# A change to a kernel

A Trainium2 kernel in raw Bass. Each change is traced through the code before it is run; then its result is given, and at the end why.

## The inputs

From the reference program:

~~~python
D_MODEL = 1024
BATCH = 1
SEQ = 1024
DEPTH = 1
CHUNK = 64
HEAD_DIM = 64
PLE_DIM = 256
EPS = 1e-6
A_HEADS = 8
A_KV_HEADS = 2
A_GROUP = A_HEADS // A_KV_HEADS
A_WINDOW = 128
A_BAND_CHUNKS = A_WINDOW // CHUNK
A_WIDTH = A_HEADS * HEAD_DIM
A_QKV = (A_HEADS + 2 * A_KV_HEADS) * HEAD_DIM
B_HEADS = 16
B_HEAD_DIM = 64
B_WIDTH = B_HEADS * B_HEAD_DIM
B_GROUPS = 2
B_STATE = 128
B_CONV = 4
B_XBC = B_WIDTH + 2 * B_GROUPS * B_STATE
B_IN = B_WIDTH + B_XBC + B_HEADS
C_HEADS = 8
C_WIDTH = C_HEADS * HEAD_DIM
C_LEFT_CHUNKS = 8
C_BAND_CHUNKS = C_LEFT_CHUNKS + 1
C_REL_FUTURE = CHUNK - 1
C_REL_PAST = 256
C_REL_SIZE = C_REL_FUTURE + C_REL_PAST + 1
C_QKV = 3 * C_WIDTH
MIX_WIDTH = A_WIDTH + B_WIDTH + C_WIDTH
IN_WIDTH = A_QKV + B_IN + C_QKV
PEER_HEADS = 8
PEER_KEYS = 128
PEER_EXPERTS = PEER_KEYS * PEER_KEYS
PEER_KEY_DIM = 256
PEER_TOPK = 16
PEER_TOKEN_BLOCK = 128
kernel_name = "hybrid_stream_swa_ssd_chunkrel_peer"
~~~

The reference program's inputs, by name, type and shape:

~~~text
x: float32 [1, 1024, 1024]
p: float32 [1, 1, 1024, 256]
mix_norm: float32 [1, 1024]
w_in: float32 [1, 1024, 4880]
a_q_norm: float32 [1, 64]
a_k_norm: float32 [1, 64]
a_sinks: float32 [1, 8]
a_out_norm: float32 [1, 512]
b_conv_w: float32 [1, 4, 1536]
b_conv_b: float32 [1, 1536]
b_dt_bias: float32 [1, 16]
b_a_log: float32 [1, 16]
b_d: float32 [1, 16]
b_out_norm: float32 [1, 1024]
c_q_norm: float32 [1, 64]
c_k_norm: float32 [1, 64]
c_rel_bias: float32 [1, 8, 320]
c_out_norm: float32 [1, 512]
w_out: float32 [1, 2048, 1024]
ffn_norm: float32 [1, 1024]
peer_w_query: float32 [1, 1024, 2048]
peer_sub_keys: float32 [1, 8, 2, 128, 128]
peer_u: float32 [1, 16384, 1024]
peer_v: float32 [1, 16384, 1024]
ple_norm: float32 [1, 1024]
ple_w_gate: float32 [1, 1024, 1024]
ple_w_proj: float32 [1, 256, 1024]
~~~

## The kernel

This version passes the check below. Parts that the changes do not touch are left out, as marked.

~~~python
from contextlib import ExitStack
import numpy as np
import concourse.bass as bass
from concourse import mybir
F32 = mybir.dt.float32
U32 = mybir.dt.uint32
ALU = mybir.AluOpType
ACT = mybir.ActivationFunctionType
AX = mybir.AxisListType
P = 128
SEQ, D = 1024, 1024
TILES = SEQ // P
# ... lines 13 to 16 left out
A_HEADS, A_KV = 8, 2
A_WIDTH, A_QKV = 512, 768
A_PAIRS = A_HEADS // 2
# ... lines 20 to 30 left out
PH, PK, PKD, TOPK = 8, 128, 256, 16
KK = PH * TOPK
GT = 2
GROUPS = TILES // GT
NG = GT * P
RW, UNIT, WCH = 3, 512, 4
RU, RV, Q = 7, 9, 4
STEPS = P // Q
MORE_U, MORE_V = 4, 4
KEPT = 2
GROW_U, GROW_V = 735, 693
# ... lines 42 to 44 left out
SEG_PARTS = 4
# ... lines 46 to 48 left out
LAST = TILES - 1
QUERY_UNITS = 4
LATER = dict(PE=0, ACT=0, DVE=0, SP=0)
PROJECTED = ("aq", "ck", "cq", "cv")
U_AKV, U_P, U_X, U_Z, U_O, U_Q, UNITS = 0, 1, 9, 15, 19, 27, 35
CONSTS = dict(mix_gain=DCH, out_gain=16, ple_gain=DCH, qk_gain=4, sink=A_HEADS, rows=3 * B_HEADS, taps=XCH * B_CONV, conv_bias=XCH,
# ... lines 55 to 62 left out
def blend(*lists):
    at = [((i + 0.5) / len(steps), n, i) for n, steps in enumerate(lists) for i in range(len(steps))]
    return [lists[n][i] for _, n, i in sorted(at)]
def half_of(half):
    return slice(half * 512, (half + 1) * 512)
def tiles_of(g):
    return range(g * GT, g * GT + GT)
def c_items(g, half):
    return [(half * 4 + i, t) for i in range(4) for t in tiles_of(g)]
def c_keys(t):
    return range(max(0, t - C_BAND + 1), t + 1)
def c_units(g, half):
    units = [[]]
    for n, (_, t) in enumerate(c_items(g, half)):
        for k in c_keys(t):
            if len(units[-1]) == 4 or (units[-1] and n - units[-1][0][0] > 1):
                units.append([])
            units[-1].append((n, k))
    return units
def a_steps(g):
    pairs = [(t, p) for t in tiles_of(g) for p in range(A_PAIRS)]
    out = [("a_s", *pairs[0]), ("a_s", *pairs[1]), ("a_t", *pairs[0])]
# ... lines 85 to 90 stand in the diff
        if i + 1 < len(pairs):
            out.append(("a_t", *pairs[i + 1]))
    return out
def project(g, unit):
    return [("p", g, unit, half) for half in range(2)]
def projected_steps(g):
# ... lines 97 to 105 stand in the diff
        items, units = c_items(g, half), c_units(g, half)
        out += [("c_s", g, half, 0), ("c_s", g, half, 1)]
        ahead = 2
        for u, parts in enumerate(units):
            out.append(("c_u", g, half, u))
            for n, k in parts:
                if k == items[n][1] and ahead < len(items):
                    out.append(("c_s", g, half, ahead))
                    ahead += 1
            if u:
                out.append(("c_v", g, half, u - 1))
# ... lines 117 to 127 stand in the diff
def scan_steps(t):
    halves = lambda kind: [(kind, t, c) for c in range(B_GROUPS)]
    sums = [("b_seg", t)] if t < GT else [("b_seg", t, i) for i in range(SEG_PARTS)]
    return sums + halves("b_turn") + [("b_cb", t)] + halves("b_off") + halves("b_diag") + halves("b_state")
def o_order(g):
    if g:
        return [(c, part) for c in range(2) for part in range(4)]
    return [(c, first + i) for first in (0, 2) for c in range(2) for i in range(2)]
def o_steps(g):
    return [("o", g, c, part) for c, part in o_order(g)]
def query_steps(g, units):
    out = []
    for u in units:
        out += project(g, f"q{u}")
# ... lines 142 to 149 stand in the diff
    first, second = (scan_steps(t) for t in tiles_of(g))
    gates = [("z_gate", t) for t in tiles_of(g)]
    turned = [[("y_t", "b", t, half) for half in range(2)] for t in tiles_of(g)]
    mixed = [("y_t", which, t, 0) for which in "ac" for t in tiles_of(g)]
    if g == 0:
        beside = blend([[step] for step in c[2:]], [silu + z[1:2], first[:1] + z[2:3]])
        out += bias + c[:2] + z[:1] + [step for steps in beside for step in steps] + [("y_n", g)] + z[3:] + mixed
        out += first[1:4] + second[:1] + first[4:6] + o[:1] + first[6:] + [("z_silu", g)] + gates[:1]
        out += second[1:4] + [("b_n", 0, 1)] + second[4:6] + o[1:2] + second[6:] + gates[1:] + [("b_n", 1, 1)]
# ... lines 159 to 161 left out
        out += turned[0] + turned[1] + o + [("n2", g * GT, GT)]
    if g == 0:
        return out
    return out + [("n2_t", t, half) for t in tiles_of(g) for half in range(2)] + [("hold", g * GT)]
def first_queries():
    turned, product = ([[(kind, t, half) for half in range(2)] for t in tiles_of(0)] for kind in ("n2_t", "p1"))
    keyed = [[("q_t", t, 0), ("q_s", t, 0)] for t in tiles_of(0)]
    return turned[0] + [("n2", 1, 1)] + product[0] + turned[1] + keyed[0] + product[1] + keyed[1]
def through_hbm(t):
# ... lines 171 to 177 stand in the diff
    t, h, s = n // KK, n // TOPK % PH, n % TOPK
    out = [("slot", n)]
    k = n // TOPK + 2
    if 2 <= k < TILES * PH and 2 <= s <= 12 and s % 2 == 0:
# ... lines 182 to 188 stand in the diff
    if t < LAST and h == 6 and s == 8 and through_hbm(t + 1):
        out.append(("un_in", t + 1))
    if n < SEQ and n % PART == PART - 1:
        out.append(("gelu", n // PART))
    if t < LAST and h == PH - 1 and s == TOPK - 1:
        out.append(("un", t + 1))
    if PART < n <= SEQ + 1 and n % PART == 1:
        out.append(("weigh", n // PART - 1))
    done = n - P - BEHIND
    if done % P == 0 and done >= 0:
        out.append(("add", done // P))
    row = n + 3 - BEHIND
    if 0 <= row < SEQ and row % (EDGE * Q) == 0:
        out.append(("spread", row // (EDGE * Q)))
# ... lines 203 to 219 left out
def beside_slots():
    todo = {}
    def put(n, step):
        todo.setdefault(n, []).append(step)
# ... lines 224 to 226 left out
    for g, (begin, end) in zip(range(1, GROUPS), FRONT_SPANS):
        steps = front_steps(g) + query_steps(g, range(QUERY_UNITS))
        cost = np.cumsum([PACE.get(st[0], 0.2) for st in steps])
        n, first, last = begin, slot_time(begin), slot_time(end)
# ... lines 231 to 235 left out
    for m in range(TILES * PARTS):
# ... lines 237 to 244 left out
def whole_program(later):
    out, todo = before_slots(), beside_slots()
    for n in range(SLOTS):
        out += slot_steps(n) + todo.get(n - later, [])
# ... lines 249 to 256 left out
class Bank:
    def __init__(self, place, before, waits, begin, done):
        self.place, self.n, self.waits, self.begin, self.done = place, before, waits, begin, done
class BankPlan:
    def __init__(self):
        self.filled, self.copied, self.banks, self.used = {}, {}, {}, {}
        self.last, self.held, self.turn = {}, {}, 0
    def take(self, key, pool, width, copies, counted=True, hold=False):
        free = [b for b in pool if b not in self.held.values()]
        places = [(b,) for b in free] if width == 1 else [(b, b + 1) for b in free if b % 2 == 0 and b + 1 in free]
        place = min(places, key=lambda banks: (max(self.used.get(b, -1) for b in banks), banks))
        name = "b" + "".join(str(b) for b in place)
        waits = sorted({self.last[b] for b in place if b in self.last})
        begin = self.copied.get(name, 0)
        self.banks[key] = Bank(name, self.filled.get(name, 0), waits, begin, begin + copies)
        self.filled[name] = self.filled.get(name, 0) + counted
        self.copied[name] = begin + copies
        self.turn += 1
        for b in place:
            self.last[b] = (name, begin + copies)
            self.used[b] = self.turn
            if hold:
                self.held[key, b] = b
    def release(self, key):
        for held in [h for h in self.held if h[0] == key]:
            self.turn += 1
            self.used[self.held.pop(held)] = self.turn
def plan_banks():
    plan = BankPlan()
    copies_of = dict(akv=3, aq=2, ck=2, cq=2, cv=1)
    singles = dict(n1_t=1, a_k=GT, a_turn=1, c_turn=1, a_t=1, c_u=1, x=3, z=1, dt=1, b_turn=2, b_cb=2, b_off=1, b_diag=1,
# ... lines 288 to 293 left out
    for n, step in order:
        kind, *at = step
        vacated = vacated or step == ("n1", 1) or kind == "p1"
# ... lines 297 to 303 left out
        elif kind == "p":
            g, unit, half = at
            for lt in range(GT):
                if half == 0 or unit == "akv":
                    plan.take(("p", g, unit, lt), pool, 1, copies_of.get(unit, 1), hold=True)
# ... lines 309 to 311 left out
        elif kind == "zh":
            g, u, half = at
            for t in tiles_of(g):
                if half == 0:
                    plan.take(("z", t, u), pool, 1, 1, hold=True)
            for t in tiles_of(g):
# ... lines 318 to 327 left out
        elif kind in ("a_s", "c_s"):
            plan.take(step, pool, 2, 2 if kind == "a_s" else 1)
        elif kind == "b_seg" and at[0] >= GT:
            plan.take(step, pool, 1, 1)
        elif kind == "cs":
            plan.take(step, pool, 1, 4 if at[0] else 5)
        elif kind == "a_v" and at[1] == 0:
            plan.take(("a_out", at[0]), pool, 1, 1, counted=False, hold=True)
        elif kind == "a_o":
            plan.release(("a_out", at[0]))
        elif kind == "c_v" and at[2] == 0:
# ... lines 339 to 341 left out
        elif kind in ("g_mm", "g_ple") and at[1] == 0:
            plan.take((kind, at[0]), pool, 2, 1, hold=(kind == "g_ple" and at[0] == LAST))
        elif kind in singles:
            t = at[1] if kind == "y_t" else at[0]
            plan.take(step, pool, 1, 4 if kind in ("n1_t", "y_t", "g_t") and by_scalar(kind, t) else singles[kind])
# ... lines 347 to 353 left out
class Trunk:
    def __init__(self, nc, ctx, io):
# ... lines 356 to 359 left out
        self.bank = plan.banks
        program = whole_program(0)
        self.sq_no = {at: n for n, at in enumerate((g, unit, lt) for g in range(GROUPS) for unit in ("akv", "aq", "ck", "cq") for lt in range(GT))}
        self.pv_no = ordinals(program, "a_v", "c_v")
        self.root_no = ordinals(program, "root")
        self.half_no = {st: n for n, st in enumerate(st for st in program if (st[0] == "p" and st[3] == 0) or st == ("p1", GT - 1, 0) or (st[0] == "o" and st[3] < 3) or (st[0] == "zh" and st[3] == 0))}
        self.ps = ctx.enter_context(nc.psum_tensor("ps", [P, 8, 512], F32))
# ... lines 367 to 394 left out
        self.cs = sb("cs", [P, HB])
# ... lines 396 to 462 left out
        self.rs = sb("rs", [P, TILES])
        self.spread = sb("spread", [P, 32 + 2 * EDGE * Q * 32])
        self.wT = sb("wT", [P, PART])
        self.scores = sb("scores", [P, 2, PH, 2 * PK])
# ... lines 467 to 488 left out
        self.after = dram("after", (SEQ, D))
# ... lines 490 to 496 left out
        for g in range(GROUPS):
            t = g * GT + GT - 1
            ends = ([("p", g, "akv", 1)] + [("p", g, unit, half) for unit in PROJECTED for half in range(2)]
                    + [("x", g, 2 * j + 1) for j in range(6)] + [("zh", g, u, half) if g else ("z", t, u) for u in range(2) for half in range(2)]
                    + o_steps(g) + [("p", g, f"q{u}", half) if g or u else ("p1", GT - 1, half) for u in range(QUERY_UNITS) for half in range(2)])
            for i, step in enumerate(ends):
                self.block_end.setdefault(step, []).append(g * UNITS + i)
        sem = lambda name: ctx.enter_context(nc.semaphore(name))
        used = sorted({b.place for b in self.bank.values()})
        self.filled = {p: sem(f"filled_{p}") for p in used}
# ... lines 507 to 514 left out
        (self.consts_in, self.row_in, self.tile_here, self.tile_held, self.h_out, self.scores_taken, self.consts_made, self.a_dist, self.ext_made,
# ... lines 516 to 519 left out
         self.raw_full, self.conv_full, self.silu_full, self.dt_soft, self.dt_exp, self.dt_done, self.dtA_full, self.tables_full,
# ... lines 521 to 524 left out
         self.stored) = (sem(name) for name in (
# ... lines 526 to 530 left out
            "raw_full conv_full silu_full dt_soft dt_exp dt_done dtA_full tables_full "
# ... lines 532 to 536 left out
    def const_parts(self):
        at, parts = 0, []
        for n in CONSTS.values():
            parts.append(self.consts[:, at:at + n])
            at += n
        return parts
    def u_slot(self, n):
        if n < GROW_U:
            return self.u_ring[:, n % RU, :], self.u_in[n % RU], n // RU * 16 + 16
        turn, slot = divmod(n - GROW_U, RU + MORE_U)
        if slot < MORE_U:
            return self.u_more[slot], self.u_in[RU + slot], turn * 16 + 16
        return self.u_ring[:, slot - MORE_U, :], self.u_in[slot - MORE_U], (GROW_U // RU + turn) * 16 + 16
# ... lines 550 to 566 left out
    def v_slot(self, n):
        if n < GROW_V:
            return self.v_ring[:, n % RV, :], self.v_in[n % RV], n // RV * 16 + 16
        turn, slot = divmod(n - GROW_V, RV + MORE_V)
        if slot < MORE_V:
            return self.v_more[:, slot, :], self.v_in[RV + slot], turn * 16 + 16
        return self.v_ring[:, slot - MORE_V, :], self.v_in[slot - MORE_V], (GROW_V // RV + turn) * 16 + 16
def sync_program(nc, sp, k, io):
# ... lines 575 to 578 left out
    def filled(key):
        b = k.bank[key]
        sp.wait_ge(k.filled[b.place], b.n + 1)
# ... lines 582 to 602 left out
    def begin():
# ... lines 604 to 626 left out
        for lt in range(GT):
# ... lines 628 to 631 left out
    def keep_tiles(g):
        for t in filter(through_hbm, tiles_of(g)):
            sp.wait_ge(k.un_full, t + 1)
            sp.dma_start(rows(k.stream, t), k.h_of(t)).then_inc(k.h_out, 16)
        if g + 1 < GROUPS:
            for lt in range(GT):
                filled(("o", g, 1, lt))
            for t in tiles_of(g + 1):
# ... lines 640 to 652 left out
        for lt in range(GT):
# ... lines 654 to 670 left out
        for half in range(2):
            sp.wait_ge(k.g_done, t + 1 + half)
            sp.dma_start(rows(k.out, t)[:, half_of(half)], k.hg[:, t % 2, half_of(half)]).then_inc(k.stored, 16)
    begin()
    for step in whole_program(LATER["SP"]):
        kind, *at = step
        if step == ("p", 0, "aq", 1):
            keep_bias_rows()
        elif step == ("p", 0, "ck", 1):
# ... lines 680 to 682 left out
        elif kind == "c_bias":
            g, i = at
            copied(("a_s", g * GT + GT - 1, A_PAIRS - 1))
            sp.wait_ge(k.skew_cut, 16 * 2 * C_HEADS)
            load_c_bias(g, i)
        elif kind == "c_s":
# ... lines 689 to 693 left out
        elif step == ("cs", 0):
# ... lines 695 to 714 left out
        for u in k.block_end.get(step, ()):
            if u + RW < GROUPS * UNITS:
                load_block(u + RW)
    sp.wait_ge(k.stored, 16 * (TILES + 1))
# ... lines 719 to 739 left out
        for lt in range(GT):
# ... lines 741 to 752 left out
        row, here, _ = k.u_slot(n)
# ... lines 754 to 765 left out
        row, here, _ = k.v_slot(n)
# ... lines 767 to 774 left out
def scalar_program(nc, act, k):
    chain = Chain(act, k.act_link)
    act_fn = nc.scalar.activation
    def filled(key):
        b = k.bank[key]
        act.wait_ge(k.filled[b.place], b.n + 1)
        return b, k.place[b.place], k.copied[b.place]
# ... lines 782 to 784 left out
    def root(mean, width):
        return act_fn(mean, mean, ACT.Sqrt, bias=k.eps[:, 0:1], scale=1.0 / width)
    def n1(g):
        if g >= 2:
            act.wait_ge(k.tile_held, g - 1)
            act.wait_ge(k.h_out, 16 * (g - 1))
        if g == 0:
            chain.link(act_fn(k.ms[:, 0:1], k.eps[:], ACT.Sqrt, bias=k.eps[:, 0:1], scale=1.0))
        for lt in range(GT):
            act.wait_ge(k.x_here[lt], 16 * (g + 1))
# ... lines 795 to 800 stand in the diff
    def a_bias(g):
        if g == 0:
            act.wait_ge(k.a_dist, 2)
        else:
            b = k.bank["q_s", g * GT - 1, QUERY_UNITS - 1]
            act.wait_ge(k.filled[b.place], b.n + 1)
        act.wait_ge(k.xn_full, GT * (g + 1))
        for i in range(A_HEADS):
            slope = float(np.float32(2.0 ** (-8.0 * (i + 1) / A_HEADS)))
# ... lines 810 to 815 left out
    def project(g, unit, half):
        if half == 0:
            return
        for lt, t in enumerate(tiles_of(g)):
            _, ps, copied_ = filled(("p", g, unit, lt))
            if unit == "akv":
# ... lines 822 to 824 left out
            elif unit == "aq":
# ... lines 826 to 830 left out
            elif unit in ("ck", "cq"):
# ... lines 832 to 839 left out
    def head_roots(g, kind):
        last = k.sq_no[g, "aq" if kind == "a" else kind, GT - 1]
        act.wait_ge(k.sq_sum, last + 1)
        at, n = dict(a=(0, 20), ck=(20, 16), cq=(36, 16))[kind]
        root(k.hm[:, at:at + n], HD).then_inc(k.rooted, 1)
    def gains():
        act.wait_ge(k.qk_ready, 2)
    def a_k(g):
        if g == 0:
            gains()
        _, ps, copied_ = filled(("a_k", g))
        for lt, t in enumerate(tiles_of(g)):
            act_fn(k.kT_a[:, t % 3, :], ps[:, lt * P:(lt + 1) * P], ACT.Copy, scale=k.qk_gain[:, 1:2]).then_inc(copied_, 1)
    def a_turn(t):
        _, ps, copied_ = filled(("a_turn", t))
        lt = t % GT
        act_fn(k.qT_a[:, :, lt * P:(lt + 1) * P], ps.rearrange("p (a n) -> p a n", n=P), ACT.Copy, scale=k.qk_gain[:, 0:1]).then_inc(copied_, 1)
    def c_turn(t, kind):
        _, ps, copied_ = filled(("c_turn", t, kind))
        lt = t % GT
        dst, gain = ((k.kT_c[:, :, t % 6, :], k.qk_gain[:, 3:4]) if kind == "ck" else
                     (k.qT_c[:, :, lt * P:(lt + 1) * P], k.qk_gain[:, 2:3]))
        act_fn(dst, ps.rearrange("p (a n) -> p a n", n=P), ACT.Copy, scale=gain).then_inc(copied_, 1)
    def a_s(t, p):
        o, lt = t * A_PAIRS + p, t % GT
        n = min(t + 1, 2) * P
        copied(("a_s", t, p))
        for side in range(2):
            i = p + 4 * side
            part = k.a_logits[:, o % 2, side, 0:n]
            act_fn(part, part, ACT.Exp, bias=k.a_neg[:, lt, i:i + 1], scale=-1.0, accum_out=k.a_sum[:, lt, i:i + 1]).then_inc(k.a_p_full, 1)
# ... lines 871 to 877 stand in the diff
    def c_s(g, half, n):
        i, t = c_items(g, half)[n]
        o, lt = (g * 2 + half) * 8 + n, t % GT
        copied(("c_s", g, half, n))
        part = k.c_logits[:, o % 2, 0:len(c_keys(t)) * P]
        act_fn(part, part, ACT.Exp, bias=k.c_neg[:, lt, i:i + 1], scale=-1.0, accum_out=k.c_sum[:, lt, i:i + 1]).then_inc(k.c_p_full, 1)
    def x_copy(g, c):
        _, ps, copied_ = filled(("x", g, c))
        o = g * XCH + c
# ... lines 887 to 901 left out
    def dt_soft(g):
# ... lines 903 to 905 left out
        act.wait_ge(k.dt_soft, g + 1)
        chain.link(act_fn(k.soft[:, 1, :], k.soft[:, 1, :], ACT.Exp, scale=-1.0))
        act_fn(k.soft[:, 1, :], k.soft[:, 1, :], ACT.Ln, bias=1.0).then_inc(k.dt_exp, 1)
    def cs(g):
        b, ps, copied_ = filled(("cs", g))
        n = GT * B_HEADS
        act_fn(k.cs[:], ps[:, 0:n], ACT.Copy).then_inc(copied_, 1)
# ... lines 913 to 919 left out
        _, ps, copied_ = filled(("z", t, u))
        act_fn(k.z_of(t // GT)[:, t % GT, u * UNIT:(u + 1) * UNIT], ps, ACT.Copy).then_inc(copied_, 1)
    def y_n(g):
# ... lines 923 to 929 left out
        root(k.ms[:, 2:6], 512).then_inc(k.yn_root, 1)
# ... lines 931 to 933 left out
    def b_seg_part(t, i):
        g, lt = divmod(t, GT)
        b, ps, copied_ = filled(("b_seg", t, i))
        if i == 0 and lt == 0:
            act.wait_ge(k.pv_done, k.pv_no["c_v", g, 1, len(c_units(g, 1)) - 1] + 1)
# ... lines 939 to 941 left out
        for j in range(heads):
            hd = i * heads + j
            at = lt * B_HEADS + hd
            last = act_fn(k.seg[:, hd, :], ps[:, j * P:(j + 1) * P], ACT.Relu, bias=k.cs[:, at:at + 1], scale=-1.0)
# ... lines 946 to 949 left out
    def b_seg(t):
        act.wait_ge(k.seg1_in if t else k.seg0_in, 16)
        lt, seg = t % GT, k.seg_of(t)
        for hd in range(B_HEADS):
            at = lt * B_HEADS + hd
            last = act_fn(seg[:, hd, :], seg[:, hd, :], ACT.Relu, bias=k.cs[:, at:at + 1], scale=-1.0)
# ... lines 956 to 960 left out
            cols = slice(j * HD, (j + 1) * HD)
            last = act_fn(dst[:, cols], ps[:, cols], ACT.Copy, scale=table[:, at + j:at + j + 1])
        return last
    def b_turn(t, c):
        b, ps, copied_ = filled(("b_turn", t, c))
        copied(("y_t", "b", t - GT, 1))
        act.wait_ge(copied_, b.begin + 1)
        scale_heads(k.y_b[:, t % GT, c * B_HALF:(c + 1) * B_HALF], ps, k.rows[:, 2, :], c * 8).then_inc(copied_, 1)
    def b_off(t, c):
        _, ps, copied_ = filled(("b_off", t, c))
        scale_heads(k.xend[:, c * B_HALF:(c + 1) * B_HALF], ps, k.from_start, t % GT * B_HEADS + c * 8).then_inc(copied_, 1)
    def b_cb(t):
        _, ps, copied_ = filled(("b_cb", t))
        act_fn(k.bnat, ps[:, 0:2 * P], ACT.Copy).then_inc(copied_, 1)
    def z_silu(g):
        for t in tiles_of(g):
            for u in range(2):
                copied(("z", t, u))
        act_fn(k.z_of(g), k.z_of(g), ACT.Silu).then_inc(k.z_full, 1)
    def b_n(t, n):
        act.wait_ge(k.gated, t + n)
        if t >= GT:
            act.wait_ge(k.bn_full, t)
        at = 6 + t % GT
        for i in range(n):
            lt = t % GT + i
            chain.link(act_fn(k.z_of(t // GT)[:, lt, :], k.y_b[:, lt, :], ACT.Square, accum_out=k.ms[:, at + i:at + i + 1]))
        root(k.ms[:, at:at + n], B_WIDTH).then_inc(k.bn_root, 1)
# ... lines 989 to 992 left out
    def n2(t, n):
        g = t // GT
        for lt in range(t % GT, t % GT + n):
# ... lines 996 to 998 left out
        root(k.rs[:, t:t + n], D).then_inc(k.n2_root, 1)
# ... lines 1000 to 1004 left out
        _, ps, copied_ = filled(("n2_t", t, half))
        lt = t % GT
        act_fn(k.uT[:, 4 * half:4 * half + 4, lt * P:(lt + 1) * P], ps.rearrange("p (c n) -> p c n", n=P), ACT.Copy).then_inc(copied_, 1)
    def q_t(t, u):
        _, ps, copied_ = filled(("q_t", t, u))
        act_fn(k.qT[:, t % GT, :], ps, ACT.Copy).then_inc(copied_, 1)
    def q_s(t, u):
        _, ps, copied_ = filled(("q_s", t, u))
        if t >= 2:
            act.wait_ge(k.scores_taken, (t - 2) * PH + 2 * u + 2)
# ... lines 1015 to 1025 left out
        _, ps, copied_ = filled(("w_turn", m))
        act_fn(k.wT[:], ps[:, 0:PART], ACT.Copy).then_inc(copied_, 1)
    def rows_of_values(m):
        _, ps, copied_ = filled(("rows", m))
# ... lines 1030 to 1034 left out
        _, ps, copied_ = filled(key)
        for c in range(4):
            act_fn(dst[:, c, :], ps[:, c * P:(c + 1) * P], ACT.Copy, scale=gains[:, c:c + 1]).then_inc(copied_, 1)
    def n1_t(t, half):
        four = slice(4 * half, 4 * half + 4)
        copy_scaled(("n1_t", t, half), k.uT[:, four, t % GT * P:(t % GT + 1) * P], k.mix_gain[:, four])
    def y_t(which, t, half):
        at = dict(a=0, b=4 + 4 * half, c=12)[which]
# ... lines 1043 to 1057 left out
    def g_root(t):
# ... lines 1059 to 1062 left out
        else:
            act.wait_ge(k.sum_full, TILES + 1)
# ... lines 1065 to 1067 left out
        root(k.g_ms[:, 0:1], D).then_inc(k.g_root, 1)
    def g_p(t):
        _, ps, copied_ = filled(("g_p", t))
        act_fn(k.p_T, ps[:, 0:PLE].rearrange("p (c n) -> p c n", n=P), ACT.Copy).then_inc(copied_, 1)
    def g_sig(t):
        b, ps, copied_ = filled(("g_mm", t))
        act.wait_ge(k.g_rs, t + 1)
        if t:
            act.wait_ge(k.g_done, t)
        if t < LAST:
            act_fn(k.gate, ps, ACT.Sigmoid, scale=k.g_ms[:, 0:1]).then_inc(copied_, 1)
            return
        for half in range(2):
            act.wait_ge(k.filled[b.place], b.n + 1 + half)
            act_fn(k.gate[:, half_of(half)], ps[:, half_of(half)], ACT.Sigmoid, scale=k.g_ms[:, 0:1]).then_inc(copied_, 1)
    act.wait_ge(k.consts_made, 6)
    for step in whole_program(LATER["ACT"]):
# ... lines 1085 to 1090 stand in the diff
        elif kind == "p":
            project(*at)
        elif kind == "root":
            head_roots(*at)
        elif kind == "a_k":
            a_k(*at)
        elif kind == "a_turn":
            a_turn(*at)
        elif kind == "c_turn":
            c_turn(*at)
        elif kind == "a_s":
# ... lines 1102 to 1109 stand in the diff
            copy_turned(step, k.pv_no["c_v", at[0], at[1], at[2]], len(c_units(at[0], at[1])[at[2]]))
        elif kind == "x":
            x_copy(*at)
        elif kind == "x_silu":
            x_silu(*at)
        elif kind == "dt_soft":
            dt_soft(*at)
        elif kind == "cs":
            cs(*at)
        elif kind == "z":
            z(*at)
        elif kind == "zh":
            g, u, half = at
            if half:
                for t in tiles_of(g):
# ... lines 1125 to 1133 left out
        elif kind == "b_cb":
            b_cb(*at)
# ... lines 1136 to 1153 left out
        elif kind == "n1_t" and by_scalar("n1_t", at[0]):
            n1_t(*at)
# ... lines 1156 to 1171 left out
def vector_program(nc, dve, k):
# ... lines 1173 to 1178 left out
    def filled(key):
        b = k.bank[key]
        dve.wait_ge(k.filled[b.place], b.n + 1)
        return b, k.place[b.place], k.copied[b.place]
# ... lines 1183 to 1210 left out
    def n1_t(t, half):
        if t == 0 and half == 0:
            dve.wait_ge(k.consts_in, 16)
        _, ps, copied_ = filled(("n1_t", t, half))
        lt = t % GT
        tt(k.uT[:, 4 * half:4 * half + 4, lt * P:(lt + 1) * P], ps.rearrange("p (c n) -> p c n", n=P),
           k.mix_gain[:, 4 * half:4 * half + 4].unsqueeze(2).broadcast_to([P, 4, P]), ALU.mult).then_inc(copied_, 1)
    def square_sums(g, unit):
        for lt in range(GT):
            b = k.bank["p", g, unit, lt]
            at, n = dict(akv=(lt * 10 + 8, 2), aq=(lt * 10, 8), ck=(20 + lt * 8, 8), cq=(36 + lt * 8, 8))[unit]
            dve.wait_ge(k.copied[b.place], b.begin + 1)
            o = k.sq_no[g, unit, lt]
            nc.vector.tensor_reduce(k.hm[:, at:at + n], heads(k.sq[:, o % 2, 0:n * HD]), axis=AX.X, op=ALU.add).then_inc(k.sq_sum, 1)
    def head_roots(g, kind):
        dve.wait_ge(k.rooted, k.root_no["root", g, kind] + 1)
        at, n = dict(a=(0, 20), ck=(20, 16), cq=(36, 16))[kind]
        chain.link(nc.vector.reciprocal(k.hm[:, at:at + n], k.hm[:, at:at + n]))
        for lt in range(GT):
            if kind == "a":
                for unit in ("akv", "aq"):
# ... lines 1232 to 1241 left out
    def a_s(t, p):
        _, ps, copied_ = filled(("a_s", t, p))
        o, (g, lt) = t * A_PAIRS + p, divmod(t, GT)
        if o == 0:
            dve.wait_ge(k.ext_out, 32)
            dve.wait_ge(k.sink_turned, 1)
        if lt == 0 and p == 0:
            dve.wait_ge(k.a_bias_full, A_HEADS * (g + 1))
        n = min(t + 1, 2) * P
        for side in range(2):
            i = p + 4 * side
# ... lines 1253 to 1263 stand in the diff
        chain.link(tt(total, total, k.a_sink[:, lt, :], ALU.add))
        chain.link(nc.vector.reciprocal(total, total))
        dve.wait_ge(k.pv_done, k.pv_no["a_v", t, A_PAIRS - 1] + 1)
        b = k.bank["a_out", t]
        tt(heads(k.y_a[:, lt, :]), heads(k.place[b.place]), spread_heads(total, A_HEADS), ALU.mult).then_inc(k.copied[b.place], 1)
    def far_bias(g, i):
        copied(("a_s", g * GT + GT - 1, A_PAIRS - 1))
        far = k.c_bias[:, i, 0:C_FAR]
        chain.link(nc.vector.memset(far, 0.0))
        nc.vector.memset(far[CHUNK:P, 0:CHUNK], -NEG).then_inc(k.far_made, 1)
    def c_s(g, half, no):
        _, ps, copied_ = filled(("c_s", g, half, no))
# ... lines 1276 to 1278 left out
        o, lt, n = (g * 2 + half) * 8 + no, t % GT, len(c_keys(t)) * P
# ... lines 1280 to 1283 left out
    def c_o(g, half):
# ... lines 1285 to 1287 left out
        dve.wait_ge(k.pv_done, k.pv_no["c_v", g, half, len(c_units(g, half)) - 1] + 1)
        b = k.bank["c_out", g, half]
        for lt in range(GT):
# ... lines 1291 to 1299 left out
            if j < B_CONV - 2:
                chain.link(ins)
        ins.then_inc(k.conv_full, 1)
    def dt(g):
        _, ps, copied_ = filled(("dt", g))
        if g == 0:
            dve.wait_ge(k.consts_in, 16)
        tt(by_tile(k.soft[:, 0, :]), by_tile(ps[:, 0:GT * B_HEADS]), row_of(0), ALU.add).then_inc(copied_, 1)
    def dt_soft(g):
# ... lines 1309 to 1314 stand in the diff
        if g == 0:
            dve.wait_ge(k.rows_ready, 1)
        if g >= 2:
            filled(("b_seg", g * GT - 1, SEG_PARTS - 1))
        stt(by_tile(k.dtA[:]), by_tile(k.dt[:]), -1.0, row_of(1), ALU.mult, ALU.mult).then_inc(k.dtA_full, 1)
    def cs(g):
        b, ps, copied_ = filled(("cs", g))
        n = GT * B_HEADS
        dve.wait_ge(copied_, b.begin + (3 if g else 4))
        tt(k.to_end[:], ps[:, 2 * P:2 * P + n], k.cs[:], ALU.subtract).then_inc(copied_, 1)
    def of_heads(table, t, c):
        at = t % GT * B_HEADS + c * 8
        return spread_heads(table[:, at:at + 8], 8)
    def b_turn(t, c):
        _, ps, copied_ = filled(("b_turn", t, c))
        cols = slice(c * B_HALF, (c + 1) * B_HALF)
        tt(heads(k.xdt[:, cols]), heads(ps), of_heads(k.dt, t, c), ALU.mult).then_inc(copied_, 1)
# ... lines 1332 to 1339 stand in the diff
        b, ps, copied_ = filled(("b_off", t, c))
        if c == 0:
            dve.wait_ge(k.tables_full, g + 1)
        cols = slice(c * B_HALF, (c + 1) * B_HALF)
        if t < GT:
            tt(heads(k.xend[:, cols]), heads(ps), of_heads(k.from_start, t, c), ALU.mult).then_inc(copied_, 1)
        tt(heads(k.state[:, cols]), heads(k.state[:, cols]), of_heads(k.whole, t, c), ALU.mult).then_inc(k.state_full, 1)
        if c == 0:
            dve.wait_ge(k.seg_exp, t + 1)
            copied(("b_cb", t))
# ... lines 1350 to 1358 left out
        _, ps, copied_ = filled(("b_diag", t, c))
# ... lines 1360 to 1362 left out
        _, ps, copied_ = filled(("b_state", t, c))
# ... lines 1364 to 1372 left out
    def y_t(which, t, half):
        _, ps, copied_ = filled(("y_t", which, t, half))
        lt = t % GT
        at = dict(a=0, b=4 + 4 * half, c=12)[which]
# ... lines 1377 to 1379 left out
        _, ps, copied_ = filled(("o", g, c, lt))
# ... lines 1381 to 1391 left out
        for lt in range(t % GT, t % GT + n):
# ... lines 1393 to 1395 left out
        for lt in range(t % GT, t % GT + n):
# ... lines 1397 to 1403 left out
    def top(kk, step):
        if step < 2:
            t, head = divmod(kk, PH)
# ... lines 1407 to 1435 left out
        else:
            par, at = kk // PH % 2, kk % PH * TOPK
            if kk >= 2 * PH:
                b = k.bank["rows", (kk - 2 * PH) // 2]
                dve.wait_ge(k.filled[b.place], b.n + 1)
                _, here, count = k.u_slot((kk - 2 * PH + 1) * TOPK - 1)
# ... lines 1442 to 1445 left out
    def g_norm(kk):
        dve.wait_ge(k.gexp_full, kk + 1)
        chain.link(nc.vector.reciprocal(k.gsum[:], k.gsum[:]))
        at = kk % PH * TOPK
        ts(k.gates[:, kk // PH % 2, at:at + TOPK], k.gexp[:], k.gsum[:, 0:1], None, ALU.mult).then_inc(k.gates_full, 1)
# ... lines 1451 to 1490 left out
        for half in range(2):
# ... lines 1492 to 1494 left out
        _, ps, copied_ = filled(("g_t", t, half))
        tt(k.fT[:, half * 4:half * 4 + 4, :], ps.rearrange("p (c n) -> p c n", n=P),
           k.ple_gain[:, half * 4:half * 4 + 4].unsqueeze(2).broadcast_to([P, 4, P]), ALU.mult).then_inc(copied_, 1)
    def g_out(t):
        b, ps, copied_ = filled(("g_ple", t))
        if t == LAST:
            mixed = k.bank["g_mm", t]
            for half in range(2):
                cols = half_of(half)
                dve.wait_ge(k.copied[mixed.place], mixed.begin + 1 + half)
                tt(k.gate[:, cols], ps[:, cols], k.gate[:, cols], ALU.mult).then_inc(copied_, 1)
                dve.wait_ge(copied_, b.begin + 1 + half)
                tt(k.hg[:, t % 2, cols], k.hg[:, t % 2, cols], k.gate[:, cols], ALU.add).then_inc(k.g_done, 1)
            return
        copied(("g_mm", t))
        tt(k.gate, ps, k.gate, ALU.mult).then_inc(copied_, 1)
        dve.wait_ge(copied_, b.done)
# ... lines 1512 to 1518 stand in the diff
                make_a_bias()
        elif kind == "n1_t" and not by_scalar("n1_t", at[0]):
            n1_t(*at)
        elif kind == "p_sum":
            square_sums(*at)
            if step == ("p_sum", 0, "akv"):
# ... lines 1525 to 1534 stand in the diff
            far_bias(*at)
        elif kind == "c_s":
            c_s(*at)
        elif kind == "c_o":
# ... lines 1539 to 1548 stand in the diff
            inverse(k.yn_root, at[0] + 1, k.ms[:, 2:6], k.yn_rs)
        elif kind == "b_turn":
            b_turn(*at)
        elif kind == "b_cb":
            b_cb(*at)
        elif kind == "b_off":
            b_off(*at)
        elif kind == "b_diag":
            b_diag(*at)
# ... lines 1558 to 1588 left out
def tensor_program(nc, pe, k):
    mm, turn = nc.tensor.matmul, nc.tensor.transpose
# ... lines 1591 to 1609 left out
    def n1_t(t, half):
        pe.wait_ge(k.xn_full, t + 1)
        ps, filled = open_(("n1_t", t, half))
        for c in range(4):
            at = (4 * half + c) * P
            last = turn(ps[:, c * P:(c + 1) * P], k.xn[:, t % GT, at:at + P], ident)
        last.then_inc(filled, 1)
    def project(g, unit, half):
        if unit == "akv":
            for t in tiles_of(g):
                for part in range(2):
                    copied(("n1_t", t, part))
            w = block(g, U_AKV)
            for lt, t in enumerate(tiles_of(g)):
# ... lines 1624 to 1628 left out
        if unit == "q0" and half == 0:
            for t in tiles_of(g):
# ... lines 1631 to 1636 left out
        for lt, t in enumerate(tiles_of(g)):
# ... lines 1638 to 1658 left out
    def a_k(g):
        pe.wait_ge(k.hn_full, hn_count(g, "a"))
        ps, filled = open_(("a_k", g))
        for lt in range(GT):
            last = turn(ps[:, lt * P:(lt + 1) * P], k.kn_a[:, lt, :], ident)
        last.then_inc(filled, 1)
    def hn_count(g, kind):
        return g * 4 * GT + dict(a=2 * GT, ck=3 * GT, cq=4 * GT)[kind]
    def a_turn(t):
        ps, filled = open_(("a_turn", t))
        for a in range(A_PAIRS):
            last = turn(ps[:, a * P:(a + 1) * P], k.qn_a[:, t % GT, a].rearrange("p s d -> p (s d)"), ident)
        last.then_inc(filled, 1)
    def c_turn(t, kind):
        pe.wait_ge(k.hn_full, hn_count(t // GT, kind))
        ps, filled = open_(("c_turn", t, kind))
        cn = k.cn[:, "kq".index(kind[1]), t % GT, :]
        for a in range(4):
            last = turn(ps[:, a * P:(a + 1) * P], cn[:, a * P:(a + 1) * P], ident)
# ... lines 1678 to 1680 left out
    def a_s(t, p):
        copied(("a_turn", t))
        copied(("a_k", t // GT))
        ps, filled = open_(("a_s", t, p))
# ... lines 1685 to 1690 left out
    def a_t(t, p):
        o = t * A_PAIRS + p
        pe.wait_ge(k.a_p_full, 2 * (o + 1))
        ps, filled = open_(("a_t", t, p))
        n = len(a_keys(t))
        for side in range(2):
            for j in range(n):
                at = (side * n + j) * P
                last = turn(ps[:, at:at + P], k.a_logits[:, o % 2, side, j * P:(j + 1) * P], ident)
        last.then_inc(filled, 1)
    def a_v(t, p):
        copied(("a_t", t, p))
        ps, _ = open_(("a_out", t)) if p == 0 else again(("a_out", t))
        no, n = k.pv_no["a_v", t, p], len(a_keys(t))
# ... lines 1705 to 1710 left out
    def y_t(which, t, half):
# ... lines 1712 to 1718 left out
        ps, filled = open_(("y_t", which, t, half))
        for c in range(4):
            last = turn(ps[:, c * P:(c + 1) * P], src[:, c * P:(c + 1) * P], ident)
        last.then_inc(filled, 1)
    def c_s(g, half, no):
        i, t = c_items(g, half)[no]
        copied(("c_turn", t, "cq"))
        copied(("c_turn", t, "ck"))
        ps, filled = open_(("c_s", g, half, no))
# ... lines 1728 to 1731 left out
    def c_u(g, half, u):
# ... lines 1733 to 1735 left out
        ps, filled = open_(("c_u", g, half, u))
        for j, (n, kt) in enumerate(parts):
            at = (kt - c_keys(items[n][1])[0]) * P
            last = turn(ps[:, j * P:(j + 1) * P], k.c_logits[:, (first + n) % 2, at:at + P], ident)
        last.then_inc(filled, 1)
    def c_v(g, half, u):
        parts, items = c_units(g, half)[u], c_items(g, half)
        copied(("c_u", g, half, u))
# ... lines 1744 to 1746 left out
        ps, _ = again(("c_out", g, half)) if u else open_(("c_out", g, half))
        no = k.pv_no["c_v", g, half, u]
# ... lines 1749 to 1756 left out
        ps, filled = open_(("x", g, c))
# ... lines 1758 to 1763 left out
        ps, filled = open_(("dt", g))
        for lt in range(GT):
# ... lines 1766 to 1769 left out
    def cs(g):
        pe.wait_ge(k.dtA_full, g + 1)
        ps, filled = open_(("cs", g))
# ... lines 1773 to 1778 left out
        ps, filled = open_(("b_seg", t, i))
# ... lines 1780 to 1784 left out
    def b_turn(t, c):
        pe.wait_ge(k.silu_full, t // GT + 1)
        ps, filled = open_(("b_turn", t, c))
        for j in range(4):
            last = turn(ps[:, j * P:(j + 1) * P], k.xbc[:, 4 * c + j, cols(t)], ident)
        last.then_inc(filled, 1)
    def b_cb(t):
        ps, filled = open_(("b_cb", t))
        for c in range(B_GROUPS):
            turn(ps[:, c * P:(c + 1) * P], k.xbc[:, 8 + c, cols(t)], ident)
# ... lines 1795 to 1804 left out
        ps, filled = open_(("b_off", t, c))
# ... lines 1806 to 1808 left out
        ps, filled = open_(("b_diag", t, c))
# ... lines 1810 to 1813 left out
    def b_state(t, c):
        pe.wait_ge(k.xend_full, t * B_GROUPS + c + 1)
        copied(("b_cb", t))
        ps, filled = open_(("b_state", t, c))
# ... lines 1818 to 1820 left out
        ps, filled = open_(("z", t, u))
# ... lines 1822 to 1824 left out
    def z_half(g, u, half):
        w = block(g, U_Z + 2 * u + half)
        for t in tiles_of(g):
# ... lines 1828 to 1834 left out
    def o(g, c, part):
        w = block(g, U_O + o_order(g).index((c, part)))
        if c == 0:
            for t in tiles_of(g):
                copied(("y_t", *(("a", t, 0), ("c", t, 0), ("b", t, 0), ("b", t, 1))[part]))
        for lt, t in enumerate(tiles_of(g)):
# ... lines 1841 to 1847 left out
    def n2_t(t, half):
        pe.wait_ge(k.un_full, t + 1)
        ps, filled = open_(("n2_t", t, half))
        for c in range(4):
            at = (4 * half + c) * P
            last = turn(ps[:, c * P:(c + 1) * P], k.un[:, t % GT, at:at + P], ident)
        last.then_inc(filled, 1)
    def q_t(t, u):
        copied(("p", t // GT, f"q{u}", t % GT))
        ps, filled = open_(("q_t", t, u))
        for j in range(4):
            last = turn(ps[:, j * P:(j + 1) * P], k.q[:, t % GT, j * P:(j + 1) * P], ident)
# ... lines 1860 to 1863 left out
        ps, filled = open_(("q_s", t, u))
# ... lines 1865 to 1874 left out
        ps, filled = open_(("rows", m))
# ... lines 1876 to 1878 left out
        ps, filled = open_(("w_turn", m))
# ... lines 1880 to 1892 left out
        for half in range(2):
# ... lines 1894 to 1899 left out
    def g_p(t):
        pe.wait_ge(k.p_in, t * 16 + 16)
        ps, filled = open_(("g_p", t))
        for c in range(PLE // P):
            last = turn(ps[:, c * P:(c + 1) * P], k.p_tok[:, c * P:(c + 1) * P], ident)
        last.then_inc(filled, 1)
    def g_t(t, half):
# ... lines 1907 to 1910 left out
        else:
            pe.wait_ge(k.sum_full, TILES + half)
        ps, filled = open_(("g_t", t, half))
        for c in range(4):
            at = (half * 4 + c) * P
            last = turn(ps[:, c * P:(c + 1) * P], k.sum_of(t)[:, at:at + P], ident)
# ... lines 1917 to 1922 left out
        ps, filled = again(("g_mm", t))
# ... lines 1924 to 1934 left out
        ps, filled = again(("g_ple", t))
# ... lines 1936 to 1941 left out
    for step in whole_program(LATER["PE"]):
        kind, *at = step
        if kind == "n1_t":
            n1_t(*at)
# ... lines 1946 to 1949 left out
        elif kind == "a_k":
            a_k(*at)
        elif kind == "a_turn":
            a_turn(*at)
        elif kind == "c_turn":
            c_turn(*at)
        elif kind == "a_s":
            a_s(*at)
        elif kind == "a_t":
            a_t(*at)
        elif kind == "a_v":
            a_v(*at)
        elif kind == "y_t":
            y_t(*at)
        elif kind == "c_s":
            c_s(*at)
        elif kind == "c_u":
            c_u(*at)
        elif kind == "c_v":
            c_v(*at)
# ... lines 1970 to 1973 left out
        elif kind == "cs":
            cs(*at)
# ... lines 1976 to 1979 left out
        elif kind == "b_cb":
            b_cb(*at)
# ... lines 1982 to 2042 left out
    for at in [0, c0 + C_WIDTH, c0, c0 + 2 * C_WIDTH]:
# ... lines 2044 to 2052 left out
def constants(of, dt_weights):
# ... lines 2054 to 2058 left out
    parts += [twice(of(name)) for name in ("a_q_norm", "a_k_norm", "c_q_norm", "c_k_norm")] + [repeated(of("a_sinks"))]
    parts += [repeated(of(name)) for name in ("b_dt_bias", "b_a_log", "b_d")] + [taps, by_channel(of("b_conv_b")), dt_weights]
    return np.ascontiguousarray(np.concatenate(parts, axis=1))
def kernel(**inputs):
# ... lines 2063 to 2069 left out
    arrays["keys_turned"] = np.ascontiguousarray(of("peer_sub_keys").reshape(2 * PH, PK, P).transpose(2, 0, 1).reshape(P, -1))
# ... lines 2071 to 2075 left out
~~~

## The check

Each version is built for the chip and then run in the instruction-level simulator with its race detector on. The run must end, and the outputs must be finite and agree with the reference within bounds. A version can fail by a data race, a semaphore race, a deadlock, NaN or inf, wrong values, a read of memory that it has not written, or a refusal by the build. The simulator fills memory that was never written with NaN and refuses most reads of bytes that still belong to an earlier tile. The race detector takes semaphore waits and drains, with what follows from them, as order. Queue order serves between TensorE's matmuls and transposes, except in the row-tile case below; on another engine it does not order a compute instruction's write after an earlier compute instruction's read, whatever the distance. It also counts as data races, when nothing orders them, two engines on one PSUM bank and 32-partition quadrant, reads included; two matmuls from different row tiles of one tiling mode into one bank and quadrant; and two Pool instructions in which different Q7 cores both read or both write the same 16 partitions, the cores being counted from each operand's start partition. A wait on an engine's compute instruction covers its earlier compute instructions. Most reads of SBUF or PSUM bytes last written under another tensor's name are refused, padding included.

## Change 1, to the kernel above

~~~diff
--- before.py
+++ after.py
@@ -85,6 +85,8 @@
     for i, (t, p) in enumerate(pairs):
         if i + 2 < len(pairs):
             out.append(("a_s", *pairs[i + 2]))
+        if p == A_PAIRS - 1:
+            out.append(("a_e", t))
         out.append(("a_v", t, p))
         if p == A_PAIRS - 1:
             out.append(("a_o", t))
@@ -97,9 +99,14 @@
     turn = lambda kind: [("c_turn", t, kind) for t in tiles_of(g)]
     (aq0, aq1), (ck0, ck1), (cq0, cq1), (cv0, cv1) = (project(g, unit) for unit in PROJECTED)
     sums = lambda unit: ("p_sum", g, unit)
-    return ([("p", g, "akv", 1), aq0, sums("akv"), aq1, ck0, sums("aq"), ("root", g, "a"), ck1] + [("a_k", g)]
-            + [("a_turn", t) for t in tiles_of(g)] + [sums("ck"), ("root", g, "ck"), cq0, cq1] + turn("ck")
-            + [cv0, sums("cq"), ("root", g, "cq"), cv1] + turn("cq"))
+    norm = lambda kind: ("hnorm", g, kind)
+    if g:
+        return ([("p", g, "akv", 1), aq0, sums("akv"), aq1, ck0, sums("aq"), ("root", g, "a"), ck1, norm("a"), sums("ck"), ("root", g, "ck"), cq0]
+                + [("a_k", g)] + [("a_turn", t) for t in tiles_of(g)] + [norm("ck"), cq1] + turn("ck")
+                + [cv0, sums("cq"), ("root", g, "cq"), cv1, norm("cq")])
+    return ([("p", g, "akv", 1), aq0, sums("akv"), aq1, ck0, sums("aq"), ("root", g, "a"), norm("a"), ck1] + [("a_k", g)]
+            + [("a_turn", t) for t in tiles_of(g)] + [sums("ck"), ("root", g, "ck"), norm("ck"), cq0, cq1] + turn("ck")
+            + [cv0, sums("cq"), ("root", g, "cq"), norm("cq"), cv1] + turn("cq"))
 def c_steps(g):
     out = []
     for half in range(2):
@@ -117,11 +124,11 @@
         out += [("c_v", g, half, len(units) - 1), ("c_o", g, half)]
     return out
 def x_steps(g):
-    out = [("dt", g), ("dt_soft", g)]
+    between = {0: [("dt_soft", g)], 1: [("dt_end", g)], 3: [("cs", g)]} if g else {1: [("cs", g)]}
+    out = [("dt", g)] if g else [("dt", g), ("dt_soft", g), ("dt_end", g)]
     for c in range(XCH):
         out.append(("x", g, c))
-        if c == 1:
-            out.append(("cs", g))
+        out += between.get(c, [])
         if c:
             out.append(("x_conv", g, c - 1))
     return out + [("x_conv", g, XCH - 1)]
@@ -142,8 +149,11 @@
         out += [(st, t, u) for st in ("q_t", "q_s") for t in tiles_of(g)]
     return out
 def front_steps(g):
-    out = [("n1", g)] + [("n1_t", t, half) for t in tiles_of(g) for half in range(2)]
-    out += projected_steps(g) + blend(a_steps(g), x_steps(g))
+    out = [("n1", g), ("n1_r", g)] + [("n1_t", t, half) for t in tiles_of(g) for half in range(2)]
+    a = a_steps(g)
+    if g:
+        a = a[:3] + [("c_turn", t, "cq") for t in tiles_of(g)] + a[3:]
+    out += projected_steps(g) + blend(a, x_steps(g))
     silu, bias = [("x_silu", g)], [("c_bias", g, 0), ("c_bias", g, 1)]
     c, o = c_steps(g), o_steps(g)
     z = [("zh", g, u, half) for u in range(2) for half in range(2)] if g else [("z", t, u) for u in range(2) for t in tiles_of(g)]
@@ -171,7 +181,7 @@
     return t >= GT and t % GT > 0
 def norm_no(t):
     return t if t < GT else GT - 1 + t // GT
-PACE = dict(n1=9.0, n1_t=1.2, p=4.7, a_k=0.7, a_turn=1.2, c_turn=1.2, a_s=0.9, a_t=1.2, a_v=0.9, c_s=1.2, c_u=1.2, c_v=0.9, x=3.7,
+PACE = dict(n1=5.0, n1_r=4.5, n1_t=1.2, p=4.7, a_k=0.7, a_turn=1.2, c_turn=1.2, a_s=0.9, a_t=1.2, a_v=0.9, c_s=1.2, c_u=1.2, c_v=0.9, x=3.7,
             dt=1.8, cs=0.4, z=4.7, zh=4.7, y_n=9.0, b_seg=1.4, b_turn=1.2, b_cb=1.0, b_off=4.0, b_diag=3.5, b_state=0.6, y_t=1.2, b_n=12.0, o=4.7, n2=10.0,
             n2_t=1.2, q_t=1.2, q_s=1.2)
 def slot_steps(n):
@@ -182,7 +192,7 @@
         out.append(("top", k, s // 2 - 1))
     if 2 <= k - 1 < TILES * PH and s == 1:
         out.append(("g_exp", k - 1))
-    if 2 <= k - 1 < TILES * PH and s == 3:
+    if 2 <= k - 1 < TILES * PH and s == 6:
         out.append(("g_norm", k - 1))
     if n == 1:
         out.append(("g_norm", 1))
@@ -795,6 +805,7 @@
             mean = k.ms[:, lt:lt + 1]
             chain.link(act_fn(k.xn[:, lt, :], k.x_in[:, lt, :], ACT.Square, accum_out=mean))
             root(mean, D).then_inc(k.n1_root, 1)
+    def n1_scale(g):
         for lt in range(GT):
             act.wait_ge(k.n1_rs, GT * g + lt + 1)
             act_fn(k.xn[:, lt, :], k.x_in[:, lt, :], ACT.Copy, scale=k.ms[:, lt:lt + 1]).then_inc(k.xn_full, 1)
@@ -871,7 +882,7 @@
     def copy_turned(key, no, n):
         _, ps, copied_ = filled(key)
         act_fn((k.pT_a if key[0] == "a_t" else k.pT_c)[:, no % 2, 0:n, :], ps[:, 0:n * P].rearrange("p (k n) -> p k n", n=P), ACT.Copy).then_inc(copied_, 1)
-    def a_o(t):
+    def a_sinks(t):
         act.wait_ge(k.se_full, t + 1)
         part = k.a_sink[:, t % GT, :]
         act_fn(part, part, ACT.Exp, scale=-1.0).then_inc(k.se_exp, 1)
@@ -1085,6 +1096,8 @@
         kind, *at = step
         if kind == "n1":
             n1(*at)
+        elif kind == "n1_r":
+            n1_scale(*at)
             a_bias(*at)
         elif kind == "p1":
             first_query(*at)
@@ -1102,8 +1115,8 @@
             a_s(*at)
         elif kind == "a_t":
             copy_turned(step, k.pv_no["a_v", at[0], at[1]], 2 * min(at[0] + 1, 2))
-        elif kind == "a_o":
-            a_o(*at)
+        elif kind == "a_e":
+            a_sinks(*at)
         elif kind == "c_s":
             c_s(*at)
         elif kind == "c_u":
@@ -1253,11 +1266,13 @@
             nc.vector.tensor_tensor_reduce(
                 out=k.a_logits[:, o % 2, side, 0:n], in0=ps[:, side * 512:side * 512 + n], in1=k.a_bias[:, i, 2 * P - n:],
                 scale=1.0, scalar=k.sink[:, i:i + 1], op0=ALU.add, op1=ALU.min, accum_out=k.a_neg[:, lt, i:i + 1]).then_inc(copied_, 1)
-    def a_o(t):
+    def a_sinks(t):
         lt = t % GT
         for p in range(A_PAIRS):
             copied(("a_s", t, p))
         tt(k.a_sink[:, lt, :], k.sink[:], k.a_neg[:, lt, :], ALU.subtract).then_inc(k.se_full, 1)
+    def a_o(t):
+        lt = t % GT
         dve.wait_ge(k.se_exp, t + 1)
         dve.wait_ge(k.a_p_full, (t + 1) * A_HEADS)
         total = k.a_sum[:, lt, :]
@@ -1309,6 +1324,7 @@
         copied(("dt", g))
         chain.link(ts(k.soft[:, 2, :], k.soft[:, 0, :], 0.0, None, ALU.max))
         stt(k.soft[:, 1, :], k.soft[:, 2, :], 2.0, k.soft[:, 0, :], ALU.mult, ALU.subtract).then_inc(k.dt_soft, 1)
+    def dt_end(g):
         dve.wait_ge(k.dt_exp, g + 1)
         tt(k.dt[:], k.soft[:, 1, :], k.soft[:, 2, :], ALU.add).then_inc(k.dt_done, 1)
         dve.wait_ge(k.dt_done, g + 1)
@@ -1332,8 +1348,7 @@
         if t < GT:
             tt(heads(k.y_b[:, t % GT, cols]), heads(ps), spread_heads(k.rows[:, 2, c * 8:c * 8 + 8], 8), ALU.mult).then_inc(copied_, 1)
     def b_cb(t):
-        b, ps, copied_ = filled(("b_cb", t))
-        dve.wait_ge(copied_, b.begin + 1)
+        _, ps, copied_ = filled(("b_cb", t))
         tt(heads(k.cbm, P), heads(ps[:, 2 * P:4 * P], P), k.tri[:].unsqueeze(1).broadcast_to([P, B_GROUPS, P]), ALU.mult).then_inc(copied_, 1)
     def b_off(t, c):
         g, o = t // GT, t * B_GROUPS + c
@@ -1512,7 +1527,7 @@
         tt(k.sum_of(t), k.sum_of(t), k.gate, ALU.add).then_inc(k.g_done, 1)
     for step in whole_program(LATER["DVE"]):
         kind, *at = step
-        if kind == "n1":
+        if kind == "n1_r":
             for lt, t in enumerate(tiles_of(at[0])):
                 inverse(k.n1_root, t + 1, k.ms[:, lt:lt + 1], k.n1_rs)
             if at[0] == 0:
@@ -1525,10 +1540,12 @@
                 make_c_bias()
             elif step == ("p_sum", 0, "aq"):
                 scale_gains()
-        elif kind == "root":
+        elif kind == "hnorm":
             head_roots(*at)
         elif kind == "a_s":
             a_s(*at)
+        elif kind == "a_e":
+            a_sinks(*at)
         elif kind == "a_o":
             a_o(*at)
         elif kind == "c_bias":
@@ -1539,10 +1556,11 @@
             c_o(*at)
         elif kind == "x_conv":
             x_conv(*at)
-        elif kind == "dt":
+        elif kind == "dt_soft":
             dt(*at)
-        elif kind == "dt_soft":
             dt_soft(*at)
+        elif kind == "dt_end":
+            dt_end(*at)
         elif kind == "cs":
             cs(*at)
         elif kind == "y_n":
~~~

### Trace

1. The hunks in order.
- `a_steps`: new step `a_e` before the last `a_v` of each tile.
- `projected_steps`: new `hnorm` steps; for g >= 1, `a_k`, `a_turn` and the `ck`/`cq` steps move.
- `x_steps`: new `dt_end`; for g >= 1, `dt_soft` and `dt_end` move in among the `x` steps, and `cs` moves from after `x1` to after `x3`.
- `front_steps`: new `n1_r`; `c_turn cq` moves in after three `a` steps.
- `PACE`: cost numbers. `slot_steps`: `g_norm` goes from s == 3 to s == 6.
- ACT: `n1` splits into `n1` and `n1_scale` (`ms`, `xn`, `n1_rs`, `xn_full`); `a_o` becomes `a_sinks` under `a_e`; dispatch follows.
- DVE: `a_o` splits into `a_sinks` and `a_o` (`a_sink`, `se_full`, `se_exp`); `dt_soft` splits off `dt_end`; `b_cb` loses a wait on `copied_`; dispatch moves for `n1_r`, `hnorm`, `a_e`, `dt_soft`, `dt_end`.

2. `a_e`. For t = 0, `a_steps` emits `a_s(0,0)`, `a_s(0,1)`, `a_t(0,0)`, and then per pair. At p = 3 it emits `a_s(1,1)`, `a_e(0)`, `a_v(0,3)`, `a_o(0)`. Does DVE `a_sinks(0)` wait for something not yet issued? It waits `copied(("a_s", t, p))` for p 0..3, all produced by DVE itself earlier in the list. It increments `se_full` to 1; ACT waits `se_full >= t + 1` and increments `se_exp`; DVE `a_o(0)` waits `se_exp >= 1`. No cycle. `a_s(1,0)` and `a_s(1,1)` write `a_neg[:, 1]`, not lane 0. At t = 2 lane 0 of `a_sink` is rewritten; its earlier reader is `chain.link(tt(total, total, k.a_sink[:, lt, :], ALU.add))` in `a_o(0)`, whose linked successor `reciprocal` and then the `pv_done` wait precede it on DVE. The linked completion is what carries that order, not the queue. Closed as far as the printed lines show; `Chain` is left out.

3. `n1`/`n1_r`. ACT `n1` does both Squares and increments `n1_root` twice; DVE at `n1_r` runs `inverse(k.n1_root, t + 1, ...)`, feeding `n1_rs`; ACT at `n1_r` waits `k.n1_rs >= GT * g + lt + 1`. For g = 0 these are 1 and 2, for g = 3 they are 7 and 8. Steps `n1` and `n1_r` are adjacent, so the instruction order on each engine is as before. `a_bias(*at)` remains on ACT after the scales. Closed by `act.wait_ge(k.n1_rs, GT * g + lt + 1)`.

4. `hnorm`. Could DVE wait for a root that ACT has not reached? For g = 0, `root` and then `hnorm` stand together, so DVE order is the old one. For g >= 1 the order is `sums("aq")`, `root a`, `ck1`, `norm a`, `sums ck`, `root ck`, `cq0`, `a_k`, `a_turn`, `norm ck`, `cq1`, `c_turn ck`, `cv0`, `sums cq`, `root cq`, `cv1`, `norm cq`. ACT `root a` waits `sq_sum` through `aq`, which DVE has summed earlier; DVE `norm a` waits `rooted`. PE `a_k` waits `hn_count(g, "a")` = 8g + 4, coming from `norm a`, which is earlier. `c_turn ck` waits 8g + 6 after `norm ck`, and `c_turn cq` waits 8g + 8 after `norm cq`. The `hm` columns 0:20, 20:36 and 36:52 are disjoint. `c_turn cq` still precedes the `c_s` steps that read `qT_c`. No cycle; closed by those counts. The bank plan's omitted lines decide when the held `p` banks are released, so that part stays open.

5. `x_steps`. For g >= 1: `dt`, `x0`, `dt_soft`, `x1`, `dt_end`, `x_conv0`, `x2`, `x_conv1`, `x3`, `cs`. DVE `dt` now runs at step `dt_soft` and waits `filled(("dt", g))`, filled by PE two steps earlier. ACT `dt_soft` waits `k.dt_soft >= g + 1`, DVE `dt_end` waits `k.dt_exp >= g + 1`, and PE `cs` waits `k.dtA_full >= g + 1`. Each producer step precedes its consumer. For g = 0 the three steps are adjacent, as before. Closed.

6. `g_norm` at s == 6. `g_exp` for head k - 1 is at s == 1 and the head's own slots begin at the next multiple of 16, so ten slots remain. DVE still waits `gexp_full >= kk + 1`. An ACT rewrite of `gexp` by the next `g_exp` comes 16 slots later; its guard is in left-out lines. Nothing printed shows a fault here.

7. `b_cb`. PE: `ps, filled = open_(("b_cb", t))`, transposes into `ps[:, 0:2P]` and further TensorE work for the rest. `singles` has `b_cb=2`, and `plan.take(step, pool, 1, ...)` uses width 1, one bank of 512 fp32. So columns 0:256 and 256:512 lie in the same 2 KiB bank, over all 128 partitions.
ACT: `_, ps, copied_ = filled(("b_cb", t))`, then `act_fn(k.bnat, ps[:, 0:2 * P], ACT.Copy).then_inc(copied_, 1)`.
DVE, after the change: `_, ps, copied_ = filled(("b_cb", t))`, then `tt(heads(k.cbm, P), heads(ps[:, 2 * P:4 * P], P), ...)`.
The deleted line `dve.wait_ge(copied_, b.begin + 1)` made DVE wait for ACT's copy. Both engines now wait only for `k.filled[b.place] >= b.n + 1`.

8. Does another path order these two reads? For DVE to follow ACT, DVE needs a signal from ACT's `b_cb(t)` or later. Before `b_cb` on DVE stand `b_turn(t, 0)` and `b_turn(t, 1)`, waiting only `filled` of their own banks, which PE fills before `b_cb`. For ACT to follow DVE, ACT would need a signal after DVE's `b_cb(t)`; ACT's preceding `b_turn` waits `copied_ >= b.begin + 1`, which for t < 2 is DVE's earlier `b_turn` multiply, and its `copied(("y_t", "b", t - GT, 1))` concerns an older tile. The ACT body of `b_cb` shows only its `filled` wait. Could PE's `filled` carry the order? PE raises it once for this take, before either read, so it releases both together. `copied(("b_cb", t))` in DVE's `b_off` comes after the read. No order remains.

9. Is a read against a read harmless because the columns differ? The Trainium skill's PSUM page says that ScalarE and VectorE reads of the same bank and quadrant collide even at disjoint columns, with wrong data and an error, and the check counts reads as well. The suspicion holds at t = 0, the first scan of group 0, and at every later tile.

10. Semaphore effect: both copies add 1 to `copied_`, now in either order. Printed readers of that take (`b_state`, `b_off`) wait for both, so the total is unambiguous; the fault is the bank access.

11. Ranking. The unordered ACT and DVE reads of one bank in `b_cb` exist on every schedule, from the first tile of group 0. No deadlock or unwritten read was found ahead of it in the printed lines. The forecast is a data race reported on the `b_cb` bank between the ScalarE copy to `bnat` and the VectorE multiply into `cbm`.

Verdict before the run: it fails with a data race (chance of passing: 4 in 100).

### Result

The version failed with a data race.

~~~text
PsumBankConflict: PSUM bank conflict (core 0): Activation READ(ps) and the earlier DVE READ(ps) both use PSUM bank 6, partitions 0-31, and nothing orders them: the earlier instruction is DVE instruction #171 and engine Activation is only synchronized with DVE instructions through #162.
Prior Instruction I-12306 : DVE TensorTensor wait:S[filled_b6]>=5 out=[dt.float32@front_set+25856:[[26118, 128], [1, 256]]] in=[dt.float32@ps_set+3328:[[4096, 128], [1, 256]], dt.float32@tri_set:[[128, 128], [0, 2], [1, 128]]] op=AluOpType.mult  update:S[copied_b6]++1
Current Instruction I-9148 : ACT Activation wait:S[filled_b6]>=5 out=[dt.float32@front_set+25600:[[26118, 128], [1, 256]]] in=[dt.float32@ps_set+3072:[[4096, 128], [1, 256]], 0, 1, 0] func=ActivationFunctionType.Copy  update:S[copied_b6]++1
~~~

## Trying a fix

Steps 7 and 8 found this fault. The message's bank 6 is that of `b_cb`: DVE #171 multiplies `ps` at +3328 into `cbm`, ACT copies `ps` at +3072 into `bnat`, and both wait only for `filled_b6` >= 5. The deleted wait on `copied_` must return.

~~~diff
--- before.py
+++ after.py
@@ -1349,5 +1349,6 @@
             tt(heads(k.y_b[:, t % GT, cols]), heads(ps), spread_heads(k.rows[:, 2, c * 8:c * 8 + 8], 8), ALU.mult).then_inc(copied_, 1)
     def b_cb(t):
-        _, ps, copied_ = filled(("b_cb", t))
+        b, ps, copied_ = filled(("b_cb", t))
+        dve.wait_ge(copied_, b.begin + 1)
         tt(heads(k.cbm, P), heads(ps[:, 2 * P:4 * P], P), k.tri[:].unsqueeze(1).broadcast_to([P, B_GROUPS, P]), ALU.mult).then_inc(copied_, 1)
     def b_off(t, c):
~~~

With the wait back, the multiply follows ACT's copy, since that copy is the only other increment of this take and DVE adds its own afterwards. ACT waits only for `filled` there, so no cycle arises. The count stays two. What weighs against it is a second fault in the moved steps, such as the split `a_sinks`, the later `g_norm` or the held banks around `hnorm`, which this first report could have hidden. Chance of passing: 77 in 100.

The patched version passed the check.

The run confirms that the restored wait closes the conflict and that the check finds no second fault behind it; the patched version was not run on a chip. It cures the fault and undoes one line of the change, keeping the rest. It gives up the overlap of the two `b_cb` reads, which the bank does not allow. No other printed place needs mending, and no run tested the moved steps one by one.

## Why change 1 failed

The deciding rule comes from the check's text, and the message applies it: two engines on one PSUM bank and quadrant conflict even when both only read. Before the change, DVE's `dve.wait_ge(copied_, b.begin + 1)` protected these lines. ACT's copy supplied the first increment of the take, so DVE's read followed it.

A run on the chip can go wrong when the reads overlap in time: the Trainium skill's PSUM page measured a ScalarE read with a VectorE read on one bank and quadrant, disjoint columns included, as raising `PSUM_COLLISION` and mostly returning wrong data. This kernel on a chip: not run.

The trace in hindsight. Steps 7 to 9 decided the case. Step 8 has a false clause, "which for t < 2 is DVE's earlier `b_turn` multiply". ACT's `b_turn` asks for `y_t` of tile `t - GT`, and DVE itself makes both copies when `t < GT`, so ACT's wait belongs to `t >= 2`. The finding stands, since that increment also precedes DVE's `b_cb`.

Two adjacency claims are also too strong, though neither bears on the fault. Step 3's "the instruction order on each engine is as before" holds only inside the `front_steps` list: for `g >= 1`, `beside_slots` places the steps by `PACE`, which now prices `n1` and `n1_r` apart, so other work may stand between them. Step 5's "For g = 0 the three steps are adjacent" holds inside `x_steps`, but `blend(a, x_steps(g))` can put `a` steps between them.

Step 8's "No order remains" leaned on left-out lines, and the message confirms it. Step 9's "at t = 0" is not named by the message. The guards of `gexp` (step 6), `Chain` (step 2) and the bank plan (step 4) rested on left-out lines. The run of the patched version, which keeps those edits, reported no fault in them.

To carry over. When a change removes a wait between two engines that access one PSUM tile, reads included, work out which banks and 32-partition quadrants each access touches, and look for another path that orders the two; disjoint columns in one bank and quadrant do not separate them.
